# A change to a kernel

A Trainium2 kernel in raw Bass. Each change is traced through the code before it is run; then its result is given, and at the end why.

## The inputs

From the reference program:

~~~python
D_MODEL = 1024
BATCH = 1
SEQ = 1024
DEPTH = 1
GRID_W = 64
CTX_LEN = 256
D_MIX = D_MODEL
HG_WIDTH = D_MIX // 2
HG_HEAD_DIM = 128
HG_HEADS = HG_WIDTH // HG_HEAD_DIM
HG_EXPAND = 128
HG_KDIM = HG_HEADS * HG_EXPAND
POOL_WIDTH = D_MIX - HG_WIDTH
POOL_WINDOWS = (2, 4, 8, 16)
POOL_GROUP = POOL_WIDTH // len(POOL_WINDOWS)
IN_COLS = 2 * HG_KDIM + HG_KDIM + 2 * HG_WIDTH + POOL_WIDTH
CHUNK = 64
N_EXPERTS = 32
TOP_K = 4
D_FF = D_MODEL
SWIGLU_LIMIT = 7.0
SWIGLU_ALPHA = 1.702
MOE_BLOCK = 128
EPS = 1e-6
kernel_name = "hybrid_hgrn2_pool_moe_dit_block"
_drawn_inputs = setup_inputs
def setup_inputs(seed: int = 0) -> dict:
    key = jax.random.key(seed)
    ks = jax.random.split(key, 26)
    L, D, E, F = DEPTH, D_MODEL, N_EXPERTS, D_FF
    nrm = lambda k, s, sc: jax.random.normal(k, s, jnp.float32) * sc
    return {
        "x": nrm(ks[0], (BATCH, SEQ, D), 1.0),
        "c": nrm(ks[1], (BATCH, D), 1.0),
        "ctx": nrm(ks[2], (BATCH, CTX_LEN, D), 1.0),
        "c_ctx": nrm(ks[3], (D,), 1.0),
        "w_ada": nrm(ks[4], (L, D, 6 * D), 0.5 / math.sqrt(D)),
        "b_ada": nrm(ks[5], (L, 6 * D), 0.02),
        "g_pre_mix": 1.0 + nrm(ks[6], (L, D), 0.02),
        "g_post_mix": 1.0 + nrm(ks[7], (L, D), 0.02),
        "g_pre_ffn": 1.0 + nrm(ks[8], (L, D), 0.02),
        "g_post_ffn": 1.0 + nrm(ks[9], (L, D), 0.02),
        "w_in": nrm(ks[10], (L, D, IN_COLS), 1.0 / math.sqrt(D)),
        "w_out": nrm(ks[11], (L, D_MIX, D), 1.0 / math.sqrt(D_MIX)),
        "hgrn_lb_logits": nrm(ks[12], (L + 1, 2, HG_KDIM), 0.1),
        "hgrn_norm": 1.0 + nrm(ks[13], (L, HG_WIDTH), 0.02),
        "pool_w": nrm(ks[14], (L, len(POOL_WINDOWS), POOL_GROUP, POOL_GROUP), 1.0 / math.sqrt(POOL_GROUP)),
        "pool_scale": 1.0 + nrm(ks[15], (L, POOL_WIDTH), 0.1),
        "w_router": nrm(ks[16], (L, D, E), 1.0 / math.sqrt(D)),
        "b_router": nrm(ks[17], (L, E), 0.01),
        "w_gate": nrm(ks[18], (L, E, D, F), 1.0 / math.sqrt(D)),
        "b_gate": nrm(ks[19], (L, E, F), 0.01),
        "w_up": nrm(ks[20], (L, E, D, F), 1.0 / math.sqrt(D)),
        "b_up": nrm(ks[21], (L, E, F), 0.01),
        "w_down": nrm(ks[22], (L, E, F, D), 1.0 / math.sqrt(F)),
        "b_down": nrm(ks[23], (L, E, D), 0.01),
    }
def setup_inputs(seed=0):
    import zlib
    import numpy as np
    out = dict(_drawn_inputs(seed))
    spreads = {}
    factors = {'ctx': 6.955,
     'c_ctx': 8.0,
     'g_pre_mix': 3.838,
     'g_post_mix': 3.349,
     'g_post_ffn': 8.0,
     'hgrn_lb_logits': 8.0,
     'hgrn_norm': 5.713,
     'b_router': 3.001,
     'b_gate': 8.0,
     'b_up': 8.0,
     'b_down': 8.0}
    for name, (base, spread) in spreads.items():
        noise = np.random.default_rng([zlib.crc32(name.encode()), seed]).standard_normal(out[name].shape)
        drawn = base * np.exp(spread * noise) if base else spread * noise
        out[name] = __import__('jax').numpy.asarray(drawn.astype(out[name].dtype))
    for name, factor in factors.items():
        out[name] = (out[name] * factor).astype(out[name].dtype)
    return out
~~~

## The kernel

This version passes the check below. Parts that the changes do not touch are left out, as marked.

~~~python
from contextlib import ExitStack
import concourse.bass as bass
from concourse import mybir
ALU = mybir.AluOpType
ACT = mybir.ActivationFunctionType
AX_X = mybir.AxisListType.X
F32 = mybir.dt.float32
BF16 = mybir.dt.bfloat16
U32 = mybir.dt.uint32
I32 = mybir.dt.int32
P = 128
KIB = 1024
# ... lines 13 to 15 left out
TOP_K = 4
# ... lines 17 to 20 left out
BLOCK = 128
HALF_BLOCK = 64
FAR = 8192.0
def hybrid_block_kernel(nc, x, c, ctx_tok, c_ctx, w_ada, b_ada, g_pre_mix, g_post_mix, g_pre_ffn,
                        g_post_ffn, w_in, w_out, lb_logits, hgrn_norm, pool_w, pool_scale, w_router,
                        b_router, w_gate, b_gate, w_up, b_up, w_down, b_down, out):
    SEQ, D = x.shape[1], x.shape[2]
    CTX = ctx_tok.shape[1]
    KT = D // P
    TL, TC = SEQ // P, CTX // P
# ... lines 31 to 33 left out
    NE = w_router.shape[2]
# ... lines 35 to 37 left out
    ITEMS = NE + TOP_K * SEQ // BLOCK - 1
    NTAB = ITEMS + 5
# ... lines 40 to 42 left out
    with ExitStack() as st:
        def sem(name):
            return st.enter_context(nc.semaphore(name))
        def region(lo, hi):
            at = [16512 + int(lo * KIB)]
            def take(name, *shape, dt=F32, parts=P):
                n = 2 if dt == BF16 else 4
                for s in shape:
                    n *= s
                t = nc.alloc_sbuf_tensor_at(name, [parts, *shape], dt, offset=at[0])
                at[0] += (n + 31) // 32 * 32
                assert at[0] <= 16512 + hi * KIB, name
                return t
            return take
        ps = st.enter_context(nc.psum_tensor("ps", [P, 8, 512], F32))
        xn_dram = nc.dram_tensor("xn_rows", [SEQ, D], F32).ap()
        y_dram = nc.dram_tensor("y_rows", [SEQ + 2 * P, D], F32).ap()
        y_halves = y_dram.rearrange("r (h c) -> (r h) c", h=2)
        hxT = region(0, 40)("hxT", KT, TOK)
        vec_rows = region(0, 1)("vec_rows", P, parts=120)
        mixT = region(40, 72)("mixT", 2 * HEADS, SEQ)
        box = [region(48, 56)("box0", 2048), region(132, 140)("box1", 2048)]
        r = region(141, 165)
        ring = [r(f"w_ring{s}", KT, QW) for s in range(3)]
        r = region(108, 140)
        ring += [r(f"w_first{s}", KT, QW) for s in range(4)]
        r = region(165, 189)
        ring += [r(f"w_first{s}", KT, QW) for s in range(4, 7)]
        diag_t = region(141, 149)("diag_t", 2 * KT, P)
        r = region(64, 108)
        x_all, junk = r("x_all", NT, D), r("junk", D)
        r = region(72, 108)
        Qd = [r("q_fwd", SEQ)[:], r("q_bwd", SEQ)[:]]
        Kd = [r("k_fwd", TOK)[:], r("k_bwd", TOK)[:]]
        Fd = [r("f_fwd", TOK)[:], r("f_bwd", TOK)[:]]
        q_s, o_tok = r("q_sig", SEQ), r("o_tok", TL, P)
        r = region(108, 132)
# ... lines 80 to 82 left out
        q_raw = r("q_raw", SEQ)
        r = region(165, 191)
# ... lines 85 to 87 left out
        pw_sb = region(191, 193)("pw_sb", NG, P)
        wo_sb = region(0, 32)("w_out", KT, D)
        x1 = region(108, 140)("x1", TL, D)
        r = region(141, 165)
        hx2T = [r("hx2T0", KT, P), r("hx2T1", KT, P)]
        xn_t = [r("xn0", D), r("xn1", D)]
# ... lines 94 to 118 stand in the diff
        sel, oh_gu, oh_d = r("sel", TL, BLOCK, dt=BF16), r("oh_gu", P, dt=BF16), r("oh_d", P, dt=BF16)
        w_tab, sidx_tab = r("w_tab", NTAB), r("sidx_tab", NTAB, 2, dt=U32)
        r = region(141, 157)
        xg, xT, h_sb, hT = r("xg", D), r("xT", KT, BLOCK), r("h_sb", D), r("hT", KT, BLOCK)
        r = region(161, 181)
        gate_sb, up_sb, sig_sb, _, yrow = (r(n, D) for n in ("gate_sb", "up_sb", "sig_sb", "gap", "yrow"))
        r = region(189, 193)
        pos, rtab = r("pos", TL, NE), r("rtab", TL, NE)
        iota_b, cnt_t = r("iota_b", BLOCK), r("cnt_t", GRID_W)
        r = region(193, 206.84375)
        ident, ones, vecT = r("ident", P), r("ones", P), r("vecT", 120)
# ... lines 130 to 133 left out
        ssq, rs_v, rs_s, rs_t, rstd = (r(n, 40) for n in ("ssq", "rs_v", "rs_s", "rs_t", "rstd"))
        wr_sb, br_sb = r("wr_sb", KT, NE), r("br_sb", NE, parts=1)
        masks = r("masks", 2, LEVELS, P // 2)
        cnt_c, cnt_r = r("cnt_c", NG, GRID_W), r("cnt_r", NG, GRID_H)
        iota_e, upper_bf, ones_bf = r("iota_e", NE), r("upper_bf", P, dt=BF16), r("ones_bf", P, dt=BF16)
        upper_f = r("upper_f", P)
        iota_i = r("iota_i", NTAB)
        posb, tok_f, sidx_f, row_f = r("posb", TL), r("tok_f", 1), r("sidx_f", 1), r("row_f", 1)
        gidx, sidx_cur = r("gidx", 1, dt=U32), r("sidx_cur", 2, dt=U32)
        row_mul, row_add = r("row_mul", 2, 2), r("row_add", 2, 2)
        slot_const, part_e, part_t = r("slot_const", TL, 3), r("part_e", 1), r("part_t", 1)
        spare = r("spare", 1)
        r = region(206.84375, 207.875)
        o_junk = r("o_junk", P)
        slot_ids = region(206.84375, 207.875)("slot_ids", 2, BLOCK)
# ... lines 149 to 248 left out
        vec_in, x_in, misc_in = sem("vec_in"), [sem(f"x_in{k}") for k in range(3)], sem("misc_in")
        ring_in = [sem(f"ring_in{s}") for s in range(len(ring))]
        consts, passed = sem("consts"), sem("passed")
        pool_chain, dve_chain, act_chain = sem("pool_chain"), sem("dve_chain"), sem("act_chain")
        vec_psum, vec_sb, cond_sig, cond_ready, lb_ready = (
            sem(n) for n in ("vec_psum", "vec_sb", "cond_sig", "cond_ready", "lb_ready"))
        lb_diff = sem("lb_diff")
        ada_psum, mod_ready = sem("ada_psum"), sem("mod_ready")
        sq_done, var_ready, root_ready = sem("sq_done"), sem("var_ready"), sem("root_ready")
        xn_ready = sem("xn_ready")
        xt0_psum, xt0_act, xt0_dve = sem("xt0_psum"), sem("xt0_act"), sem("xt0_dve")
        proj_psum, proj_evac = sem("proj_psum"), sem("proj_evac")
        qk_ready, lev_psum, lev_put = sem("qk_ready"), sem("lev_psum"), sem("lev_put")
        diag_psum, diag_put = sem("diag_psum"), sem("diag_put")
        kT_psum, kT_ready, u_psum, state_ready = sem("kT_psum"), sem("kT_ready"), sem("u_psum"), sem("state_ready")
        o_psum, o_ready = sem("o_psum"), sem("o_ready")
        box_used = sem("box_used")
        gated = sem("gated")
        wo_in, x1_in, brow_in = sem("wo_in"), sem("x1_in"), sem("brow_in")
        diag_ready, zeros_set = sem("diag_ready"), sem("zeros_set")
        yx_psum, yx_used, xn2_ready, xt2_psum, xt2_ready = (
# ... lines 270 to 277 stand in the diff
        xg_in, xT_psum, xT_ready = sem("xg_in"), sem("xT_psum"), sem("xT_ready")
        oh_ready, gu_used, gate_ready, gu_evac, sig_ready, h_ready = (
            sem(n) for n in ("oh_ready", "gu_used", "gate_ready", "gu_evac", "sig_ready", "h_ready"))
        hT_psum, hT_ready, d_used, yr_ready = sem("hT_psum"), sem("hT_ready"), sem("d_used"), sem("yr_ready")
        sidx_copied, y_added = sem("sidx_copied"), sem("y_added")
        fin_sq, fin_ready, out_done = (sem(n) for n in ("fin_sq", "fin_ready", "out_done"))
        Y_ZERO = SEQ // P + 2
        W_GATE, W_UP, W_DOWN = (w[0].rearrange("e (k p) n -> e p k n", p=P) for w in (w_gate, w_up, w_down))
        def last_item(eng):
            return eng.value_load(int_n[0:1, 0:1], min_val=NE - 1, max_val=ITEMS - 1)
        def item_expert(eng, m):
            return eng.value_load(int_e[0:1, bass.ds(m, 1)], min_val=0, max_val=NE - 1)
        def item_variant(eng, m):
            return eng.value_load(int_v[0:1, bass.ds(m, 1)], min_val=0, max_val=1)
        def last_item_of(eng, e):
            return eng.value_load(int_last[0:1, bass.ds(e, 1)], min_val=0, max_val=ITEMS - 1)
# ... lines 294 to 303 left out
        def _(sp):
# ... lines 305 to 341 left out
            for part in range(3):
                for m, b in enumerate((b_gate, b_up, b_down)):
                    sp.dma_start(bias_rows[part * NE:(part + 1) * NE, m, :], b[0]).then_inc(brow_in, 16)
# ... lines 345 to 354 left out
            sp.wait_ge(tables, 1)
# ... lines 356 to 371 left out
            sp.dma_start(out[0, (TL - 1) * P:SEQ, :], x1[:, TL - 1, :]).then_inc(out_done, 16)
            sp.wait_ge(out_done, 16 * TL)
        @block.gpsimd
        def _(pool):
            count = [0]
            def link(ins):
                count[0] += 1
                ins.then_inc(pool_chain, 1)
                pool.wait_ge(pool_chain, count[0])
# ... lines 381 to 443 left out
            for g, w in enumerate(WINDOWS):
# ... lines 445 to 482 left out
                G.tensor_tensor(ug, m, ug, ALU.subtract).then_inc(box_used, 1)
# ... lines 484 to 498 left out
            G.tensor_copy(bias_pc[2 * NE:3 * NE], bias_rows[2 * NE:3 * NE]).then_inc(pieces, 1)
            for k in range(2):
                pool.wait_ge(xn2_out[k], 16 * TL // 2)
            pool.wait_ge(tables, 1)
            n_last = last_item(pool)
            def gather(m):
# ... lines 505 to 508 left out
                G.indirect_dma_start(xg[:], None, xn_dram,
                                     bass.IndirectOffsetOnAxis(ap=gidx[:, 0:1], axis=0)).then_inc(xg_in, 16)
# ... lines 511 to 530 left out
        def _(act):
            A = nc.scalar
            count = [0]
            def link(ins):
                count[0] += 1
                ins.then_inc(act_chain, 1)
                act.wait_ge(act_chain, count[0])
            def root(n, lo, hi):
                act.wait_ge(var_ready, n + 1)
                A.activation(rs_s[:, lo:hi], rs_v[:, lo:hi], ACT.Sqrt).then_inc(root_ready, 1)
            act.wait_ge(vec_sb, 1)
            A.activation(sigc[:], vecT[:, V_C:V_C + 2 * KT], ACT.Sigmoid).then_inc(cond_sig, 1)
            act.wait_ge(lb_diff, 1)
            A.activation(lbT[:, 0, :], lbd[:], ACT.Sigmoid)
            A.activation(lbT[:, 1, :], lbd[:], ACT.Sigmoid, scale=-1.0).then_inc(lb_ready, 1)
            def evacuate(us):
                for ui in us:
# ... lines 548 to 550 left out
                    if kind == "a":
# ... lines 552 to 554 left out
                        A.copy(ada_rows[:, ai % 2, :], b[:, 0:QW]).then_inc(proj_evac, 1)
                    elif kind == "v":
# ... lines 557 to 559 left out
                        if t < TL:
                            A.copy(v_tok[:, t, :], b[:, 0:P])
                            A.activation(sig_g[:, t, :], b[:, P:2 * P], ACT.Sigmoid).then_inc(proj_evac, 1)
                        else:
                            A.copy(v_tok[:, t, :], b[:, 0:P]).then_inc(proj_evac, 1)
                    elif kind == "f":
                        h, d, part = a[:3]
# ... lines 567 to 572 left out
                    elif kind == "q":
                        h, _, part = a[:3]
# ... lines 575 to 577 left out
                        A.copy(q_raw[:, part * 512:part * 512 + 512], b).then_inc(proj_evac, 1)
                    elif kind == "u":
                        g, part = a[:2]
                        A.copy(mixT[:, HEADS + g, part * 512:part * 512 + 512], b).then_inc(proj_evac, 1)
# ... lines 582 to 591 left out
                    elif kind == "gain":
                        k, half = a[:2]
                        A.copy(gain[k][:, half * HALF:(half + 1) * HALF], b).then_inc(proj_evac, 1)
            evacuate(range(n_ada_first))
            def squares(k):
                t0, nt, _ = XPARTS[k]
                act.wait_ge(x_in[k], 16)
                for t in range(t0, t0 + nt):
                    ins = A.activation(junk[:], x_all[:, t, :], ACT.Square, accum_out=ssq[:, t:t + 1])
# ... lines 601 to 607 left out
            for g, (k, t0, nt, s) in enumerate(XGROUPS):
                if g == KT:
                    squares(2)
                if g % 2 == 0:
                    act.wait_ge(xt0_psum, g + 1)
                    A.activation(hxT[:, k, t0 * P:(t0 + nt) * P], ps[:, 3 + g % 4, 0:nt * P], ACT.Identity,
# ... lines 614 to 616 left out
            for h in range(HEADS):
# ... lines 618 to 622 left out
                for j, (d, lo, hi) in enumerate(BATCHES):
# ... lines 624 to 626 left out
                    A.copy(kT_sb[j % 2][:, 0:(hi - lo) * P], ps[:, 5, 0:(hi - lo) * P]).then_inc(kT_ready, 1)
                    evacuate(head_units[h][LEVELS + j])
                for half in range(2):
                    act.wait_ge(o_psum, 2 * h + half + 1)
                    for k in range(4):
                        ch = 4 * half + k
                        link(A.activation(o_junk[:], ps[:, 5 + half, k * P:(k + 1) * P], ACT.Square,
                                          accum_out=ssq[:, h * TL + ch:h * TL + ch + 1]))
                    A.copy(o_tok[:, 4 * half:4 * half + 4, :],
# ... lines 636 to 638 left out
            def transposed_tile(t):
                act.wait_ge(xt2_psum, t + 1)
                if t >= 2:
                    act.wait_ge(logit_psum, t - 1)
                for k in range(KT):
# ... lines 644 to 649 stand in the diff
                A.activation(wide_t[:], ps[:, b:b + 2, :].rearrange("p a n -> p (a n)"), ACT.Square,
                             accum_out=ssq[:, 0:1]).then_inc(sq_done, 1)
                root(ROOT_YX + 2 * t, 0, 1)
                act.wait_ge(yx_used, t + 1)
                if t >= 2:
                    act.wait_ge(xn2_out[t % 2], 16 * (t // 2))
                    act.wait_ge(xt2_psum, t - 1)
                A.activation(xn_t[t % 2][:], x1[:, t, :], ACT.Square, accum_out=ssq[:, 0:1]).then_inc(sq_done, 1)
# ... lines 658 to 666 stand in the diff
                    for k in range(4 * half, 4 * half + 4):
                        last = A.activation(xT[:, k, :], ps[:, 6 + half, (k % 4) * P:(k % 4 + 1) * P], ACT.Identity,
                                            bias=mod[:, 3 * KT + k, 0:1], scale=A2[:, k:k + 1])
                last.then_inc(xT_ready, 1)
            def sigmoid(m):
                act.wait_ge(gate_ready, m + 1)
                A.activation(sig_sb[:], gate_sb[:], ACT.Sigmoid, scale=SWIGLU_ALPHA).then_inc(sig_ready, 1)
            def weighted_rows(m):
# ... lines 675 to 678 left out
                A.activation(yrow[:], ps[:, 4:6, :].rearrange("p a n -> p (a n)"), ACT.Copy,
                             scale=w_tab[:, bass.ds(m, 1)]).then_inc(yr_ready, 1)
            act.wait_ge(tables, 1)
# ... lines 682 to 694 left out
            for t in range(TL):
                act.wait_ge(y_in[t % 2], 16 * (t // 2 + 1))
                A.activation(wide_t[:], xn_t[t % 2][:], ACT.Square, accum_out=ssq[:, 0:1]).then_inc(fin_sq, 1)
                root(ROOT_YX + 2 * TL + t, 0, 1)
        @block.vector
        def _(dve):
            V = nc.vector
            count = [0]
            def link(ins):
                count[0] += 1
                ins.then_inc(dve_chain, 1)
                dve.wait_ge(dve_chain, count[0])
            n_root = [0]
            def rsqrt(n, lo, hi, width):
# ... lines 709 to 713 left out
                link(V.reciprocal(rs_s[:, c_], rs_s[:, c_]))
                link(V.tensor_tensor(rs_t[:, c_], rs_s[:, c_], rs_s[:, c_], ALU.mult))
                link(V.tensor_tensor(rs_t[:, c_], rs_t[:, c_], rs_v[:, c_], ALU.mult))
                link(V.tensor_scalar(rs_t[:, c_], rs_t[:, c_], -0.5, 1.5, ALU.mult, ALU.add))
                link(V.tensor_tensor(rstd[:, c_], rs_s[:, c_], rs_t[:, c_], ALU.mult))
# ... lines 719 to 721 left out
            V.tensor_tensor(lbd[:], vecT[:, V_LB:V_LB + 2 * HEADS], vecT[:, V_LB + 2 * HEADS:V_LB + 4 * HEADS],
                            ALU.subtract).then_inc(lb_diff, 1)
# ... lines 724 to 773 left out
            for h in range(HEADS):
# ... lines 775 to 784 left out
                for d in range(2):
                    V.tensor_tensor(Qd[d], q_s[:], Fd[d][:, 0:SEQ], ALU.mult).then_inc(qk_ready, 1)
                if h:
                    gate_head(h - 1)
                for half in range(2):
                    dve.wait_ge(diag_psum, 2 * h + half + 1)
                    V.copy_predicated(att[:, 4 * half:4 * half + 4, :],
                                      ident[:].bitcast(U32).unsqueeze(1).to_broadcast([P, 4, P]),
                                      ps[:, 5 + half, :].rearrange("p (c t) -> p c t", t=P)).then_inc(diag_put, 1)
                dve.wait_ge(diag_put, 2 * h + 2)
                for lv in range(LEVELS):
                    w = 1 << lv
                    nb = P // (2 * w)
                    for d in range(2):
                        dve.wait_ge(lev_psum, 2 * (h * LEVELS + lv) + d + 1)
                        for part in range(2):
                            mk = masks[:, d, lv, :]
                            last = V.copy_predicated(
                                att[:, 4 * part:4 * part + 4, :].rearrange("p c (b two j) -> p c b two j", two=2, j=w
                                                                           )[:, :, :, 1 - d, :],
                                mk.bitcast(U32).rearrange("p (b j) -> p b j", j=w).unsqueeze(1).to_broadcast(
                                    [P, 4, nb, w]),
                                ps[:, 3 + d, part * 256:part * 256 + 256].rearrange("p (c b j) -> p c b j", c=4, j=w))
                        last.then_inc(lev_put, 1)
                        q_half, k_half = (1, 0) if d == 0 else (0, 1)
                        V.tensor_tensor(blocks(Qd[d], w, q_half), blocks(Qd[d], w, q_half),
                                        firsts(Fd[d], w, 1 - q_half, SEQ), ALU.mult)
# ... lines 812 to 838 left out
            link(V.scalar_tensor_tensor(out=A2[:], in0=mod[:, 4 * KT:5 * KT, 0], scalar=1.0,
                                        in1=vecT[:, V_GPF:V_GPF + KT], op0=ALU.add, op1=ALU.mult))
            V.tensor_tensor(diag_t[:], ident[:].unsqueeze(1).to_broadcast([P, 2 * KT, P]),
                            gpost[:].rearrange("p a k -> p (a k)").unsqueeze(2).to_broadcast([P, 2 * KT, P]),
                            ALU.mult).then_inc(diag_ready, 1)
# ... lines 844 to 849 stand in the diff
                rsqrt(ROOT_YX + 2 * t, 0, 1, D)
                yx = ps[:, b:b + 2, :].rearrange("p a n -> p (a n)")
                link(V.scalar_tensor_tensor(out=wide_t[:], in0=yx, scalar=rstd[:, 0:1], in1=gain[0][:],
                                            op0=ALU.mult, op1=ALU.mult))
                V.tensor_tensor(x1[:, t, :], x1[:, t, :], wide_t[:], ALU.add).then_inc(yx_used, 1)
                dve.wait_ge(sq_done, len(XPARTS) + 2 + 2 * t)
                rsqrt(ROOT_YX + 1 + 2 * t, 0, 1, D)
                if t >= 2:
# ... lines 858 to 934 stand in the diff
                e = item_expert(dve, m)
                v = item_variant(dve, m)
                lk(V.tensor_scalar(posb[:], pos[:, :, bass.ds(e, 1)].rearrange("p t o -> p (t o)"),
                                   tab_b[:, bass.ds(m, 1)], None, ALU.subtract))
                V.tensor_tensor(sel[:], slot_ids[:, bass.ds(v, 1), :].to_broadcast([P, TL, BLOCK]),
                                posb[:].unsqueeze(2).to_broadcast([P, TL, BLOCK]), ALU.is_equal
                                ).then_inc(sel_ready, 1)
            def slots(m, lk, first=False):
# ... lines 943 to 948 left out
                lk(V.tensor_reduce(out=tok_f[:], in_=t3[:, 0:2], axis=AX_X, op=ALU.add))
                V.tensor_copy(gidx[:], tok_f[:])
                lk(V.scalar_tensor_tensor(out=sidx_f[:], in0=t3[:, 2:3], scalar=spare[:, 0:1], in1=tok_f[:],
                                          op0=ALU.mult, op1=ALU.subtract))
# ... lines 953 to 958 left out
                V.tensor_reduce(out=w_tab[:, bass.ds(m, 1)],
                                in_=t3[:, 3:RW].rearrange("p (a e) -> p e a", a=3)[:, bass.ds(e, 1), :].rearrange(
                                    "p o a -> p (o a)"), axis=AX_X, op=ALU.add).then_inc(idx_ready, 1)
            def one_hot(out, m):
                return V.tensor_scalar(out[:], part_e[:].to_broadcast([P, P]), tab_e[:, bass.ds(m, 1)], None,
                                       ALU.is_equal)
# ... lines 965 to 1027 left out
        def _(pe):
            T = nc.tensor
            pe.wait_ge(consts, 1)
            pe.wait_ge(vec_in, 160)
            T.transpose(ps[:, 7, 0:120], vec_rows[:], ident[0:120, 0:120]).then_inc(vec_psum, 1)
# ... lines 1033 to 1044 left out
            def run(us):
                for ui in us:
# ... lines 1047 to 1080 left out
                    else:
                        for k in range(KT):
# ... lines 1083 to 1087 left out
                            elif kind == "f":
                                h, d, part = a[:3]
                                lo, hi = ((0, 512), (512, SEQ), (SEQ, TOK))[part]
                                last = T.matmul(b[:, 0:hi - lo], w[:, k, d * P:(d + 1) * P], hxT[:, k, lo:hi], **go)
                            elif kind == "q":
                                part = a[2]
                                last = T.matmul(b, w[:, k, 0:P], hxT[:, k, part * 512:part * 512 + 512], **go)
                            else:
                                g, part = a[:2]
# ... lines 1097 to 1114 left out
            for h in range(HEADS):
# ... lines 1116 to 1125 left out
                for lv in range(LEVELS):
                    w = 1 << lv
                    for d in range(2):
# ... lines 1129 to 1131 left out
                        for ch in range(TL):
                            cs = slice(ch * P, (ch + 1) * P)
                            q = Qd[d][:, cs].rearrange("p (b two j) -> p b two j", two=2, j=w)[:, :, 1 - d, :]
                            last = T.matmul(ps[:, 3 + d, ch * 64:(ch + 1) * 64], Kd[d][:, cs], q,
# ... lines 1136 to 1138 left out
                for j, (d, lo, hi) in enumerate(BATCHES):
# ... lines 1140 to 1143 left out
                    for n in range(lo, hi):
                        ch = SCAN[d][n]
                        last = T.transpose(ps[:, 5, (n - lo) * P:(n - lo + 1) * P], Kd[d][:, ch * P:(ch + 1) * P],
                                           ident[:])
# ... lines 1148 to 1154 left out
                    for n in range(lo, hi):
                        ch = SCAN[d][n]
                        last = T.matmul(ps[:, 6, (n - lo) * P:(n - lo + 1) * P],
# ... lines 1158 to 1162 left out
                for half in range(2):
                    for k in range(4):
                        ch = 4 * half + k
                        o = ps[:, 5 + half, k * P:(k + 1) * P]
                        T.matmul(o, att[:, ch, :], v_tok[:, ch, :], start=True, stop=False)
                        T.matmul(o, Qd[0][:, ch * P:(ch + 1) * P], states[0][:, ch, :], start=False, stop=False)
                        last = T.matmul(o, Qd[1][:, ch * P:(ch + 1) * P], states[1][:, TL - 1 - ch, :],
# ... lines 1170 to 1173 left out
            def yx(t, ks):
                for b in range(2):
                    for k in ks:
                        last = T.matmul(ps[:, YX_BANK[t % 2] + b, :], mixT[:, k, t * P:(t + 1) * P],
                                        wo_sb[:, k, b * 512:b * 512 + 512], start=k == KT - 1, stop=k == HEADS - 1)
# ... lines 1179 to 1185 stand in the diff
                    run(range(window[HEADS + 1], len(units)))
                    pe.wait_ge(proj_evac, len(units))
                    yx(t, K_LATE).then_inc(yx_psum, 1)
                elif t < TL:
                    if t >= 2:
                        pe.wait_ge(yx_used, t - 1)
                    yx(t, K_EARLY + K_LATE).then_inc(yx_psum, 1)
                if 1 <= t <= TL:
                    pe.wait_ge(xn2_ready, t)
                    if t >= 2:
                        pe.wait_ge(xt2_ready, t - 1)
                    for k in range(KT):
# ... lines 1198 to 1217 stand in the diff
                    pe.wait_ge(gu_evac, m - 1)
                apart(pe)
                for t in range(TL):
                    last = T.matmul(ps[:, 3, 0:RW], sel[:, t, :], rtab_bf[:, t, :], start=t == 0, stop=t == TL - 1)
                last.then_inc(sel_psum, 1)
            def rows(m):
# ... lines 1224 to 1227 left out
                for k in range(KT):
                    last = T.transpose(ps[:, 6 + k // 4, (k % 4) * P:(k % 4 + 1) * P], xg[:, k * P:(k + 1) * P],
                                       ident[:])
# ... lines 1231 to 1244 left out
            def whole_gate_up(m, e):
                for b in range(4):
# ... lines 1247 to 1249 left out
                    T.matmul(ps[:, b, :], oh_gu[:], bias_pc[:, b // 2, (b % 2) * 512:(b % 2) * 512 + 512], start=True,
                             stop=False)
                for k in range(KT):
                    pe.wait_ge(gu_in[k], e * 32 + 32)
                    for b in range(4):
                        last = T.matmul(ps[:, b, :], xT[:, k, :], wgt[b // 2][:, k, (b % 2) * 512:(b % 2) * 512 + 512],
                                        start=False, stop=k == KT - 1)
                    last.then_inc(gu_used, 1)
            def small_gate_up(m, e):
                N = HALF_BLOCK
                pe.wait_ge(idx_ready, m + 2)
                apart(pe)
                for w in range(2):
                    for j in range(2):
                        T.matmul(ps[N * j:N * j + N, 2 * w, :], oh_gu[:, 0:N], bias_pc[:, w, j * 512:j * 512 + 512],
                                 start=True, stop=False)
                for k in range(KT):
                    pe.wait_ge(gu_in[k], e * 32 + 32)
                    for w in range(2):
                        for j in range(2):
                            last = T.matmul(ps[N * j:N * j + N, 2 * w, :], xT[:, k, 0:N],
# ... lines 1271 to 1311 left out
            pe.wait_ge(tables, 1)
            n_last = last_item(pe)
            pe.wait_ge(pieces, 1)
# ... lines 1315 to 1349 left out
~~~

## The check

Each version is built for the chip and then run in the instruction-level simulator with its race detector on. The run must end, and the outputs must be finite and agree with the reference within bounds. A version can fail by a data race, a semaphore race, a deadlock, NaN or inf, wrong values, a read of memory that it has not written, or a refusal by the build. The simulator fills memory that was never written with NaN and refuses most reads of bytes that still belong to an earlier tile. The race detector takes semaphore waits and drains, with what follows from them, as order. Queue order serves between TensorE's matmuls and transposes, except in the row-tile case below; on another engine it does not order a compute instruction's write after an earlier compute instruction's read, whatever the distance. It also counts as data races, when nothing orders them, two engines on one PSUM bank and 32-partition quadrant, reads included; two matmuls from different row tiles of one tiling mode into one bank and quadrant; and two Pool instructions in which different Q7 cores both read or both write the same 16 partitions, the cores being counted from each operand's start partition. A wait on an engine's compute instruction covers its earlier compute instructions. Most reads of SBUF or PSUM bytes last written under another tensor's name are refused, padding included.

## Change 1, to the kernel above

~~~diff
--- before.py
+++ after.py
@@ -94,25 +94,23 @@
         gain = [None, r("gain_ffn", D)]
         gain[0] = r("gain_mix", D)
         bias_rows = region(165, 177)("bias_rows", 3, D)
-        r = region(141, 149)
-        item_is = r("item_is", NTAB, NE, dt=BF16)
-        n_before, tab_n, tab_v = (r(n, NTAB) for n in ("n_before", "tab_n", "tab_v"))
-        r = region(165, 177)
-        item_cmp = r("item_cmp", NTAB, NE, dt=BF16)
         bias_pc = region(181, 187)("bias_pc", 3, D, dt=BF16)
         rtab_bf = region(187, 189)("rtab_bf", TL, RW, dt=BF16)
         wide_t = region(177, 181)("wide_t", D)
         r = region(64, 72)
-        logit, mask, onehot, wtmp = (r(n, TL, NE) for n in ("logit", "mask", "onehot", "wtmp"))
-        mask_bf = r("mask_bf", TL, NE, dt=BF16)
+        tab_e, tab_b = r("tab_e", NTAB), r("tab_b", NTAB)
+        int_e, int_v = r("int_e", NTAB, dt=I32), r("int_v", NTAB, dt=I32)
+        int_last, int_n = r("int_last", NE, dt=I32), r("int_n", 8, dt=I32)
+        cnt, many, end_e, is_it = r("cnt", NE), r("many", NE, TL), r("end_e", NE), r("is_it", NE)
+        by_e, of_e = r("by_e", 3, NE), r("of_e", 3, NE)
+        of_it, tab_it, first_it = r("of_it", 3), r("tab_it", 3), r("first_it", 2)
+        tab_diag = r("tab_diag", 3, NTAB)
+        r = region(165, 177)
+        logit, mask = r("logit", TL, NE), r("mask", TL, NE)
+        oh_j, wtmp = r("oh_j", TL, NE), r("wtmp", TL, NE)
+        mask_bf, cum_bf = r("mask_bf", TL, NE, dt=BF16), r("cum_bf", TL, NE, dt=BF16)
         w_route, top_v, top_f = r("w_route", TL, TOP_K), r("top_v", TL, 8), r("top_f", TL, 8)
-        top_i = r("top_i", TL, 8, dt=U32)
-        row_t = r("row_t", 3, TL)
-        cnt, blocks_e, end_e = r("cnt", NE), r("blocks_e", NE), r("end_e", NE)
-        start_e, rest_e, small_e = r("start_e", NE), r("rest_e", NE), r("small_e", NE)
-        tab_e, tab_b = r("tab_e", NTAB), r("tab_b", NTAB)
-        int_v = r("int_v", NTAB, dt=I32)
-        int_e, int_last, int_n = r("int_e", NTAB, dt=I32), r("int_last", NE, dt=I32), r("int_n", 8, dt=I32)
+        top_i, w_sum = r("top_i", TL, 8, dt=U32), r("w_sum", TL)
         r = region(0, 64)
         wgt = [r(n, KT, D) for n in ("w_gate_e", "w_up_e")] + [region(72, 104)("w_down_e", KT, D)]
         r = region(104, 108)
@@ -270,8 +268,9 @@
             sem(n) for n in ("yx_psum", "yx_used", "xn2_ready", "xt2_psum", "xt2_ready"))
         xn2_out, y_in = [[sem(f"{n}{k}") for k in range(2)] for n in ("xn2_out", "y_in")]
         logit_psum, pieces = sem("logit_psum"), sem("pieces")
-        top_diff, top_exp, mask_ready, pos_psum, tables = (
-            sem(n) for n in ("top_diff", "top_exp", "mask_ready", "pos_psum", "tables"))
+        top_diff, top_exp, mask_ready, cum_ready, pos_psum = (
+            sem(n) for n in ("top_diff", "top_exp", "mask_ready", "cum_ready", "pos_psum"))
+        diag_tab, tab_psum, tables = sem("diag_tab"), sem("tab_psum"), sem("tables")
         gu_in, dn_in = [[sem(f"{m}_in{k}") for k in range(KT)] for m in ("gu", "dn")]
         sel_ready, sel_psum, idx_ready, ids_ready = (
             sem(n) for n in ("sel_ready", "sel_psum", "idx_ready", "ids_ready"))
@@ -644,6 +643,10 @@
                     last = A.activation(hx2T[t % 2][:, k, :], ps[:, 5 + k // 4, (k % 4) * P:(k % 4 + 1) * P],
                                         ACT.Identity, bias=mod[:, 3 * KT + k, 0:1], scale=A2[:, k:k + 1])
                 last.then_inc(xt2_ready, 1)
+            def exponents(t):
+                act.wait_ge(top_diff, t + 1)
+                A.activation(w_route[:, t, :], w_route[:, t, :], ACT.Exp, accum_out=w_sum[:, t:t + 1]
+                             ).then_inc(top_exp, 1)
             for t in range(TL):
                 b = YX_BANK[t % 2]
                 act.wait_ge(yx_psum, t + 1)
@@ -658,9 +661,12 @@
                 root(ROOT_YX + 1 + 2 * t, 0, 1)
                 if t >= 1:
                     transposed_tile(t - 1)
+                if t >= 3:
+                    exponents(t - 3)
+                    A.activation(rs_s[:, 39:40], ones[:, 0:1], ACT.Sqrt)
             transposed_tile(TL - 1)
-            act.wait_ge(top_diff, 1)
-            A.activation(w_route[:], w_route[:], ACT.Exp).then_inc(top_exp, 1)
+            for t in range(TL - 3, TL):
+                exponents(t)
             def rows_transposed(m):
                 for half in range(2):
                     act.wait_ge(xT_psum, m * 2 + (half + 1))
@@ -844,6 +850,42 @@
             gate_head(HEADS - 1)
             dve.wait_ge(proj_evac, len(units))
             dve.wait_ge(x1_in, 16)
+            def choose(t):
+                dve.wait_ge(logit_psum, t + 1)
+                link(V.tensor_copy(logit[:, t, :], ps[:, 7, t * NE:(t + 1) * NE]))
+                link(V.max(top_v[:, t, :], logit[:, t, :]))
+                link(V.max_index(top_i[:, t, :], top_v[:, t, :], logit[:, t, :]))
+                link(V.tensor_copy(top_f[:, t, :], top_i[:, t, :]))
+                link(V.tensor_scalar(mask[:, t, :], iota_e[:], top_f[:, t, 0:1], None, ALU.is_equal))
+                for j in range(1, TOP_K):
+                    link(V.scalar_tensor_tensor(out=mask[:, t, :], in0=iota_e[:], scalar=top_f[:, t, j:j + 1],
+                                                in1=mask[:, t, :], op0=ALU.is_equal, op1=ALU.add))
+                V.tensor_copy(mask_bf[:, t, :], mask[:, t, :]).then_inc(mask_ready, 1)
+                if t:
+                    dve.wait_ge(cum_ready, t)
+                    V.tensor_tensor(cum_bf[:, t, :], cum_bf[:, t - 1, :], mask[:, t, :], ALU.add
+                                    ).then_inc(cum_ready, 1)
+                else:
+                    V.tensor_copy(cum_bf[:, t, :], mask[:, t, :]).then_inc(cum_ready, 1)
+                V.tensor_scalar(w_route[:, t, :], top_v[:, t, 0:TOP_K], top_v[:, t, 0:1], None, ALU.subtract
+                                ).then_inc(top_diff, 1)
+            def weigh(t):
+                dve.wait_ge(top_exp, t + 1)
+                link(V.reciprocal(w_sum[:, t:t + 1], w_sum[:, t:t + 1]))
+                link(V.tensor_scalar(w_route[:, t, :], w_route[:, t, :], w_sum[:, t:t + 1], None, ALU.mult))
+                link(V.tensor_scalar(rtab[:, t, :], iota_e[:], top_f[:, t, 0:1], w_route[:, t, 0:1], ALU.is_equal,
+                                     ALU.mult))
+                for j in range(1, TOP_K):
+                    link(V.tensor_scalar(oh_j[:, t, :], iota_e[:], top_f[:, t, j:j + 1], w_route[:, t, j:j + 1],
+                                         ALU.is_equal, ALU.mult))
+                    link(V.tensor_tensor(rtab[:, t, :], rtab[:, t, :], oh_j[:, t, :], ALU.add))
+                for piece in range(3):
+                    part = rtab_bf[:, t, 3 + piece * NE:3 + (piece + 1) * NE]
+                    link(V.tensor_copy(part, rtab[:, t, :]))
+                    if piece < 2:
+                        link(V.tensor_tensor(rtab[:, t, :], rtab[:, t, :], part, ALU.subtract))
+            dve.wait_ge(pieces, 1)
+            link(V.tensor_copy(rtab_bf[:, :, 0:3], slot_const[:]))
             for t in range(TL):
                 b = YX_BANK[t % 2]
                 dve.wait_ge(sq_done, len(XPARTS) + 1 + 2 * t)
@@ -858,77 +900,54 @@
                     dve.wait_ge(xn2_out[t % 2], 16 * (t // 2))
                     dve.wait_ge(xt2_psum, t - 1)
                 V.tensor_scalar(xn_t[t % 2][:], x1[:, t, :], rstd[:, 0:1], None, ALU.mult).then_inc(xn2_ready, 1)
-            dve.wait_ge(logit_psum, TL)
-            link(V.tensor_copy(logit[:], ps[:, 7, 0:TL * NE].rearrange("p (t e) -> p t e", e=NE)))
-            for t in range(TL):
-                link(V.max(top_v[:, t, :], logit[:, t, :]))
-                link(V.max_index(top_i[:, t, :], top_v[:, t, :], logit[:, t, :]))
-            link(V.tensor_copy(top_f[:], top_i[:]))
-            V.tensor_tensor(w_route[:], top_v[:, :, 0:TOP_K], top_v[:, :, 0:1].to_broadcast([P, TL, TOP_K]),
-                            ALU.subtract).then_inc(top_diff, 1)
-            dve.wait_ge(top_exp, 1)
-            link(V.tensor_reduce(out=row_t[:, 0, :], in_=w_route[:], axis=AX_X, op=ALU.add))
-            link(V.reciprocal(row_t[:, 0, :], row_t[:, 0, :]))
-            link(V.tensor_tensor(w_route[:], w_route[:],
-                                 row_t[:, 0, :].unsqueeze(2).to_broadcast([P, TL, TOP_K]), ALU.mult))
-            link(V.memset(mask[:], 0.0))
-            link(V.memset(rtab[:], 0.0))
-            e_grid = iota_e[:].unsqueeze(1).to_broadcast([P, TL, NE])
-            for j in range(TOP_K):
-                link(V.tensor_tensor(onehot[:], e_grid, top_f[:, :, j:j + 1].to_broadcast([P, TL, NE]), ALU.is_equal))
-                link(V.tensor_tensor(mask[:], mask[:], onehot[:], ALU.add))
-                link(V.tensor_tensor(wtmp[:], onehot[:], w_route[:, :, j:j + 1].to_broadcast([P, TL, NE]), ALU.mult))
-                link(V.tensor_tensor(rtab[:], rtab[:], wtmp[:], ALU.add))
-            V.tensor_copy(mask_bf[:], mask[:]).then_inc(mask_ready, 1)
-            V.tensor_copy(rtab_bf[:, :, 0:3], slot_const[:])
-            for piece in range(3):
-                part = rtab_bf[:, :, 3 + piece * NE:3 + (piece + 1) * NE]
-                link(V.tensor_copy(part, rtab[:]))
-                if piece < 2:
-                    link(V.tensor_tensor(rtab[:], rtab[:], part, ALU.subtract))
-            dve.wait_ge(pos_psum, 1)
+                if t >= 2:
+                    choose(t - 2)
+                if t >= 3:
+                    weigh(t - 3)
+            choose(TL - 2)
+            weigh(TL - 3)
+            choose(TL - 1)
+            weigh(TL - 2)
+            dve.wait_ge(pos_psum, TL + 1)
             link(V.tensor_copy(cnt[:], ps[:, 0, TL * NE:(TL + 1) * NE]))
+            link(V.tensor_tensor(many[:], cnt[:].unsqueeze(2).to_broadcast([P, NE, TL]),
+                                 slot_const[:, :, 1].unsqueeze(1).to_broadcast([P, NE, TL]), ALU.is_gt))
+            link(V.tensor_reduce(out=by_e[:, 1, :], in_=many[:], axis=AX_X, op=ALU.add))
+            link(V.tensor_scalar(by_e[:, 1, :], by_e[:, 1, :], 1.0, None, ALU.max))
+            link(V.tensor_tensor_scan(end_e[:], ones[:, 0:NE], by_e[:, 1, :], 0.0, ALU.mult, ALU.add))
+            link(V.tensor_tensor(by_e[:, 0, :], end_e[:], by_e[:, 1, :], ALU.subtract))
+            link(V.scalar_tensor_tensor(out=by_e[:, 2, :], in0=by_e[:, 1, :], scalar=float(-BLOCK), in1=cnt[:],
+                                        op0=ALU.mult, op1=ALU.add))
+            link(V.tensor_scalar(by_e[:, 2, :], by_e[:, 2, :], float(HALF_BLOCK - BLOCK), None, ALU.is_le))
+            item = slot_const[:, 0, 0:1]
+            link(V.tensor_scalar(is_it[:], end_e[:], item, None, ALU.is_le))
+            link(V.tensor_reduce(out=tab_it[:, 0:1], in_=is_it[:], axis=AX_X, op=ALU.add))
+            link(V.tensor_scalar(tab_it[:, 0:1], tab_it[:, 0:1], float(NE - 1), None, ALU.min))
+            link(V.scalar_tensor_tensor(out=is_it[:], in0=by_e[:, 0, :], scalar=item, in1=is_it[:], op0=ALU.is_le,
+                                        op1=ALU.subtract))
+            link(V.tensor_tensor(of_e[:], by_e[:], is_it[:].unsqueeze(1).to_broadcast([P, 3, NE]), ALU.mult))
+            link(V.tensor_reduce(out=of_it[:], in_=of_e[:], axis=AX_X, op=ALU.add))
+            link(V.tensor_scalar(of_it[:, 0:1], of_it[:, 0:1], -1.0, item, ALU.mult, ALU.add))
+            link(V.tensor_scalar(first_it[:, 0:1], of_it[:, 0:1], 0.0, None, ALU.is_equal))
+            link(V.tensor_tensor(of_it[:, 1:3], of_it[:, 1:3], first_it[:, 0:1].to_broadcast([P, 2]), ALU.mult))
+            link(V.scalar_tensor_tensor(out=of_it[:, 0:1], in0=of_it[:, 0:1], scalar=-1.0, in1=of_it[:, 1:2],
+                                        op0=ALU.add, op1=ALU.add))
+            link(V.tensor_scalar(tab_it[:, 1:2], of_it[:, 0:1], float(BLOCK), None, ALU.mult))
+            link(V.tensor_scalar(tab_it[:, 2:3], of_it[:, 2:3], -1.0, 1.0, ALU.mult, ALU.add))
+            V.tensor_tensor(tab_diag[:], ident[:, 0:NTAB].unsqueeze(1).to_broadcast([P, 3, NTAB]),
+                            tab_it[:].unsqueeze(2).to_broadcast([P, 3, NTAB]), ALU.mult).then_inc(diag_tab, 1)
+            link(V.tensor_scalar(end_e[:], end_e[:], -1.0, None, ALU.add))
+            link(V.tensor_copy(int_last[:], end_e[:]))
+            link(V.tensor_copy(int_n[:, 0:1], end_e[:, NE - 1:NE]))
+            dve.wait_ge(tab_psum, 1)
+            link(V.tensor_copy(int_e[:], ps[:, 1, 0:NTAB]))
+            link(V.tensor_copy(int_v[:], ps[:, 1, 2 * NTAB:3 * NTAB]))
+            link(V.tensor_copy(tab_e[:], ps[:, 1, 0:NTAB]))
+            V.tensor_copy(tab_b[:], ps[:, 1, NTAB:2 * NTAB]).then_inc(tables, 1)
             link(V.scalar_tensor_tensor(out=pos[:], in0=ps[:, 0, 0:TL * NE].rearrange("p (t e) -> p t e", e=NE),
                                         scalar=FAR, in1=mask[:], op0=ALU.add, op1=ALU.mult))
             link(V.tensor_scalar(pos[:], pos[:], -FAR, None, ALU.add))
-            link(V.memset(blocks_e[:], 1.0))
-            for k in range(1, SEQ // BLOCK):
-                link(V.scalar_tensor_tensor(out=blocks_e[:], in0=cnt[:], scalar=float(BLOCK * k), in1=blocks_e[:],
-                                            op0=ALU.is_gt, op1=ALU.add))
-            link(V.tensor_tensor_scan(end_e[:], ones[:, 0:NE], blocks_e[:], 0.0, ALU.mult, ALU.add))
-            dve.wait_ge(logit_psum, TL)
-            link(V.tensor_tensor(start_e[:], end_e[:], blocks_e[:], ALU.subtract))
-            link(V.tensor_scalar(rest_e[:], blocks_e[:], -1.0, float(BLOCK), ALU.add, ALU.mult))
-            link(V.tensor_tensor(small_e[:], cnt[:], rest_e[:], ALU.subtract))
-            link(V.tensor_scalar(small_e[:], small_e[:], float(HALF_BLOCK), None, ALU.is_le))
-            dve.wait_ge(pieces, 1)
-            i_grid = iota_i[:].unsqueeze(2).to_broadcast([P, NTAB, NE])
-            def by_expert(v):
-                return v[:].unsqueeze(1).to_broadcast([P, NTAB, NE])
-            link(V.tensor_tensor(item_cmp[:], i_grid, by_expert(end_e), ALU.is_ge))
-            link(V.tensor_reduce(out=tab_e[:], in_=item_cmp[:], axis=AX_X, op=ALU.add))
-            link(V.tensor_scalar(tab_e[:], tab_e[:], float(NE - 1), None, ALU.min))
-            link(V.tensor_tensor(item_is[:], i_grid, by_expert(start_e), ALU.is_ge))
-            link(V.tensor_tensor(item_is[:], item_is[:], item_cmp[:], ALU.subtract))
-            link(V.tensor_tensor(item_cmp[:], item_is[:], by_expert(start_e), ALU.mult))
-            link(V.tensor_reduce(out=n_before[:], in_=item_cmp[:], axis=AX_X, op=ALU.add))
-            link(V.tensor_tensor(n_before[:], iota_i[:], n_before[:], ALU.subtract))
-            link(V.tensor_scalar(tab_b[:], n_before[:], float(BLOCK), float(-BLOCK), ALU.mult, ALU.add))
-            link(V.tensor_scalar(n_before[:], n_before[:], 0.0, None, ALU.is_equal))
-            link(V.tensor_tensor(item_cmp[:], item_is[:], by_expert(blocks_e), ALU.mult))
-            link(V.tensor_reduce(out=tab_n[:], in_=item_cmp[:], axis=AX_X, op=ALU.add))
-            link(V.tensor_scalar(tab_n[:], tab_n[:], float(BLOCK), None, ALU.mult))
-            link(V.tensor_tensor(tab_n[:], tab_n[:], n_before[:], ALU.mult))
-            link(V.tensor_tensor(tab_b[:], tab_b[:], tab_n[:], ALU.add))
-            link(V.tensor_tensor(item_cmp[:], item_is[:], by_expert(small_e), ALU.mult))
-            link(V.tensor_reduce(out=tab_v[:], in_=item_cmp[:], axis=AX_X, op=ALU.add))
-            link(V.tensor_tensor(tab_v[:], tab_v[:], n_before[:], ALU.mult))
-            link(V.tensor_scalar(tab_v[:], tab_v[:], -1.0, 1.0, ALU.mult, ALU.add))
-            link(V.tensor_copy(int_v[:], tab_v[:]))
-            link(V.tensor_copy(int_e[:], tab_e[:]))
-            link(V.tensor_scalar(end_e[:], end_e[:], -1.0, None, ALU.add))
-            link(V.tensor_copy(int_last[:], end_e[:]))
-            V.tensor_copy(int_n[:, 0:1], end_e[:, NE - 1:NE]).then_inc(tables, 1)
+            weigh(TL - 1)
             dve.wait_ge(tables, 1)
             n_last = last_item(dve)
             def build_sel(m, lk):
@@ -1179,7 +1198,7 @@
                 return last
             K_EARLY, K_LATE = [*range(KT - 1, HEADS - 1, -1), *range(HEADS - 1)], [HEADS - 1]
             pe.wait_ge(wo_in, 16 * KT)
-            for t in range(TL + 2):
+            for t in range(TL + 3):
                 if t == 0:
                     pe.wait_ge(proj_evac, window[HEADS])
                     yx(t, K_EARLY)
@@ -1198,20 +1217,28 @@
                         last = T.transpose(ps[:, 5 + k // 4, (k % 4) * P:(k % 4 + 1) * P],
                                            xn_t[(t - 1) % 2][:, k * P:(k + 1) * P], ident[:])
                     last.then_inc(xt2_psum, 1)
-                if t >= 2:
+                if 2 <= t < TL + 2:
                     pe.wait_ge(xt2_ready, t - 1)
                     lg = ps[:, 7, (t - 2) * NE:(t - 1) * NE]
                     for k in range(KT):
                         T.matmul(lg, hx2T[t % 2][:, k, :], wr_sb[:, k, :], start=k == 0, stop=False)
                     T.matmul(lg, ones[0:1, :], br_sb[:], start=False, stop=True).then_inc(logit_psum, 1)
-            pe.wait_ge(mask_ready, 1)
-            for t in range(TL):
-                for j in range(t + 1):
-                    T.matmul(ps[:, 0, t * NE:(t + 1) * NE], upper_bf[:] if j == t else ones_bf[:], mask_bf[:, j, :],
-                             start=j == 0, stop=j == t)
-            for t in range(TL):
-                last = T.matmul(ps[:, 0, TL * NE:(TL + 1) * NE], ones_bf[:], mask_bf[:, t, :], start=t == 0, stop=t == TL - 1)
-            last.then_inc(pos_psum, 1)
+                if t >= 3:
+                    p = t - 3
+                    pe.wait_ge(mask_ready, p + 1)
+                    last = T.matmul(ps[:, 0, p * NE:(p + 1) * NE], upper_bf[:], mask_bf[:, p, :], start=True,
+                                    stop=p == 0)
+                    if p:
+                        pe.wait_ge(cum_ready, p)
+                        last = T.matmul(ps[:, 0, p * NE:(p + 1) * NE], ones_bf[:], cum_bf[:, p - 1, :], start=False,
+                                        stop=True)
+                    last.then_inc(pos_psum, 1)
+            pe.wait_ge(cum_ready, TL)
+            T.matmul(ps[:, 0, TL * NE:(TL + 1) * NE], ones_bf[:], cum_bf[:, TL - 1, :], start=True, stop=True
+                     ).then_inc(pos_psum, 1)
+            pe.wait_ge(diag_tab, 1)
+            T.matmul(ps[:, 1, 0:3 * NTAB], ones[:], tab_diag[:].rearrange("p a n -> p (a n)"), start=True, stop=True
+                     ).then_inc(tab_psum, 1)
             def slot_sums(m):
                 pe.wait_ge(sel_ready, m + 1)
                 if not (isinstance(m, int) and m < 2):
~~~

### Trace

1. The diff, hunk by hunk.
- Allocation: the table tiles stay or are new in `region(64, 72)` (`tab_e` to `tab_diag`). The routing tiles `logit`, `mask`, `oh_j`, `wtmp`, `mask_bf`, `cum_bf`, `w_route`, `top_*`, `w_sum` move to `region(165, 177)`, the bytes of `bias_rows`.
- Semaphores: `cum_ready`, `diag_tab`, `tab_psum` are added.
- ScalarE: `exponents(t)` per tile, waiting on `top_diff`, accumulating into `w_sum`, plus an extra Sqrt into `rs_s[:, 39:40]`.
- VectorE: `choose(t)` and `weigh(t)` run inside the tile loop; `choose` reads `ps[:, 7, ...]`; `pieces` is awaited before the loop.
- VectorE tail: tables are built per partition, from bank 0 and bank 1; `tables` moves; `pos` and `weigh(TL - 1)` follow it.
- TensorE: the loop runs to `TL + 3`; per-tile position matmuls go into bank 0; a table matmul goes into bank 1.

2. Sizes. TL = 8, NE = 32, ITEMS = 32 + 32 − 1 = 63, NTAB = 68. Region 64–72: four tables at 288 B, 128 + 32, `cnt` 128, `many` 1024, 128, 128, 384, 384, three at 32, `tab_diag` 832; the total is 4416 B of 8192. Region 165–177: 4096 + 1024 + 128 + 768 + 32 = 6048 B of 12288. The table matmul writes 204 columns, under the 512 of one bank.

3. Do the routing tiles overwrite `bias_rows` while it is read? The printed reader is Pool's `G.tensor_copy(bias_pc[2 * NE:3 * NE], bias_rows[2 * NE:3 * NE]).then_inc(pieces, 1)`. VectorE's `dve.wait_ge(pieces, 1)` now stands before the loop and so before any `choose`. ScalarE's `w_sum` and `w_route` writes follow `top_diff`, which follows that wait. The alias is closed for the printed reader.

4. Bank 7: the logit matmuls against `choose`. TensorE in iteration t writes logit tile t − 2:
`lg = ps[:, 7, (t - 2) * NE:(t - 1) * NE]`, then `.then_inc(logit_psum, 1)`.
VectorE reads in `choose(t)`:
`dve.wait_ge(logit_psum, t + 1)` and `link(V.tensor_copy(logit[:, t, :], ps[:, 7, t * NE:(t + 1) * NE]))`.
The removed code waited for `logit_psum` = 8 before its one read. Now tile s is read after its own write only. Both accesses span 128 partitions, so all four quadrants. The Trainium skill, "PSUM — Partial Sum Buffer", states that two engines on one bank and quadrant collide even on disjoint columns. The question: is the read of tile s ordered with the write of tile s + 1?

5. Tile 0 by hand. VectorE iteration 2 increments `xn2_ready` to 3 and then calls `choose(0)`, which waits for `logit_psum` ≥ 1 (TensorE iteration 2) and reads columns 0:32. TensorE iteration 3 writes columns 32:64 of bank 7. Its waits up to that point are `yx_used` ≥ 2, `xn2_ready` ≥ 3 and `xt2_ready` ≥ 2.
- `yx_used` = 2 comes from VectorE iteration 1, before `choose(0)`.
- `xn2_ready` = 3 comes from the instruction just before `choose(0)`.
- `xt2_ready` = 2 comes from `transposed_tile(1)` in ScalarE iteration 2. Its waits so far: `yx_psum` ≥ 3, `var_ready`, `yx_used` ≥ 3, `xn2_out[0]` ≥ 16, `xt2_psum` ≥ 2. The VectorE events among them precede the `xn2_ready` increment of iteration 2. `top_diff` is first awaited in ScalarE iteration 3.
- `pe.wait_ge(mask_ready, p + 1)` with p = 0 would cover `choose(0)`'s read, but it stands after the logit matmuls of iteration 3.
In the other direction, the read waits for `logit_psum` ≥ 1, not 2. Nothing VectorE awaited earlier comes from that point of TensorE iteration 3. The printed waits leave the pair unordered.

6. Middle and last trips. For s = 3, `choose(3)` follows `xn2_ready` = 6, and TensorE iteration 6 writes columns 128:160 after `xn2_ready` ≥ 6 and `xt2_ready` ≥ 5. The latest `mask_ready` value awaited is 3, from iteration 5, covering only `choose(2)`. `xt2_ready` = 5 comes in ScalarE iteration 5, ahead of `exponents(2)`. The gap is the same. For s = 6, TensorE iteration 9 writes tile 7 after `xt2_ready` ≥ 8, which follows `exponents(4)` only, while `choose(6)` reads columns 192:224. Only `choose(7)` has no later logit write. Seven pairs share bank 7 without order.

7. Bank 0. TensorE writes `ps[:, 0, p * NE:(p + 1) * NE]` from iteration 3, while `yx` still runs. The value of `YX_BANK` is left out, so an overlap with bank 0 cannot be judged. Each group from p = 1 on is `start=True` then `start=False` with no other bank 0 matmul printed between; a later start clears bits, not data. VectorE's `dve.wait_ge(pos_psum, TL + 1)` matches 8 + 1 increments. The `pos` read of bank 0 now follows `tables`; the printed `whole_gate_up` writes bank 0, and its first waits are left out.

8. Semaphore counts and cycles. `top_diff`, `top_exp`, `mask_ready`, `cum_ready` each get 8 increments from one engine. `exponents(0)` in ScalarE iteration 3 needs `choose(0)` from VectorE iteration 2. `weigh(0)` in VectorE iteration 3 needs that `exponents(0)`, which sits after `transposed_tile(2)`, needing `xt2_psum` ≥ 3 and so `xn2_ready` ≥ 3, already given. TensorE iteration 3 needs `mask_ready` ≥ 1 after raising `logit_psum`. In the tail, `choose(7)` needs `logit_psum` = 8 from iteration 9, which needs `transposed_tile(7)`, ahead of `exponents(5)`. No cycle forms.

9. The extra Sqrt. `A.activation(rs_s[:, 39:40], ones[:, 0:1], ACT.Sqrt)` touches column 39; the loop's roots use column 0. It repeats five times, each separated by VectorE waiting on `root_ready` and ScalarE waiting on a later `var_ready`, which chains the writes.

10. Neighbours on VectorE. The unlinked `mask_bf`, `cum_bf` and `w_route` writes read linked data and write separate slices. `cum_bf[:, t - 1, :]` is read behind `dve.wait_ge(cum_ready, t)`. Counts per partition stay at most 8, exact in bf16. `end_e` is rewritten after linked reads. `rtab[:, t, :]` and `oh_j` are written before being read. The bank 1 reads follow `tab_psum`.

11. Tables. Partition p plays item p, if `slot_const[:, 0, 0:1]` holds the partition index; its fill is left out. The block count `max(1, sum(cnt > ...))` and the small test `cnt − 128·blocks ≤ −64` match the old formulas when `slot_const[:, :, 1]` is 128·t.

12. Weighing. Space fits and the waits form no cycle. The bank 7 conflict of steps 4 to 6 rests on missing order, not timing, so the detector should meet it on any schedule, first at `choose(0)` against logit tile 1. A possible bank 0 overlap would be the same kind of fault. The forecast is a data race by PSUM bank conflict.

Verdict before the run: it fails with a data race (chance of passing: 4 in 100).

### Result

The version failed with a data race.

~~~text
PsumBankConflict: PSUM bank conflict (core 0): PE WRITE(ps) and the earlier DVE READ(ps) both use PSUM bank 7, partitions 0-31, and nothing orders them: the earlier instruction is DVE instruction #550 and engine PE is only synchronized with DVE instructions through #549.
Prior Instruction I-2822 : DVE TensorCopy wait:S[logit_psum]>=1 out=[dt.float32@logit_116_set:[[256, 128], [1, 32]]] in=[dt.float32@ps_set+3584:[[4096, 128], [1, 32]]]  update:S[dve_chain]++1
Current Instruction I-6426 :  PE Matmult wait:S[xt2_ready]>=2 out=[dt.float32@ps_set+3616:[[4096, 128], [1, 32]]] in=[dt.float32@wr_sb_166_set:[[256, 128], [1, 32]], dt.float32@hx2T1_91_set:[[1024, 128], [1, 128]]] start_tensor_calc=True stop_tensor_calc=False tile_size=(128, 128) tile_position=(0, 0) 
~~~

## Trying a fix

Steps 4 and 5 found this: DVE #550, waiting `logit_psum` ≥ 1, is `choose(0)` reading bank 7 columns 0:32; the Matmult waiting `xt2_ready` ≥ 2 opens logit tile 1. PE must await `mask_ready` before each later tile, closing all seven pairs of step 6.

~~~diff
--- before.py
+++ after.py
@@ -1219,4 +1219,6 @@
                     last.then_inc(xt2_psum, 1)
                 if 2 <= t < TL + 2:
+                    if t >= 3:
+                        pe.wait_ge(mask_ready, t - 2)
                     pe.wait_ge(xt2_ready, t - 1)
                     lg = ps[:, 7, (t - 2) * NE:(t - 1) * NE]
~~~

In TensorE iteration t, `mask_ready` ≥ t − 2 follows `choose(t - 3)`, whose bank 7 copy is linked before that increment, so every next logit write comes later. `choose(t - 3)` needs only `logit_psum` ≥ t − 2, raised one iteration earlier, and the exponents ahead of it need `xt2_psum` already raised, so no cycle forms. The remaining risk is a hidden second fault, chiefly bank 0 if the left-out `YX_BANK` names it, or aliases in left-out lines. Chance of passing: 80 in 100.

The patched version passed the check.

The run confirms that the bank 7 race is gone and no second fault shows in the simulator; the patched version was not run on a chip. The patch cures the fault but adds more order than needed: `mask_ready` follows the copy by the top-4 search and the mask, so their overlap with the next logit matmuls is given up. The cause's "must await `mask_ready`" is too strong: an increment on the copy itself would also serve.

## Why change 1 failed

The rule comes from the Trainium skill, "PSUM — Partial Sum Buffer": two engines may not use one bank and quadrant together, even on disjoint columns. Before the change, `dve.wait_ge(logit_psum, TL)` held the single read until all eight tiles were written, so the same matmuls were safe.

By that page, an overlap on a chip raises `PSUM_COLLISION` (status 1004) and corrupts the read; how often these two would overlap is not run.

The trace in hindsight. Steps 4 and 5 decided it, and they hold.

Several steps rested on left-out lines: step 3 (any other reader of `bias_rows`), step 7 (`YX_BANK`, the first waits of `whole_gate_up`), step 9 (VectorE's `root_ready` wait) and step 11 (the `slot_const` fill). The patched version keeps the routing tiles over `bias_rows`, the bank 0 matmuls, the `pos` read, the extra Sqrt and the table arithmetic. These doubts are therefore settled for the simulator's check only. The six later pairs of step 6 were not reported, and by the code the wait on `mask_ready` covers them as well.

To carry over. When one PSUM read after a whole loop becomes a read per tile inside it, check that the next matmul into the same bank and quadrant is ordered after the previous tile's read. Disjoint columns do not separate two engines within a bank and quadrant.
